# A change to a kernel

A Trainium2 kernel in Tile. Each change is traced through the code before it is run; then its result is given, and at the end why.

## The inputs

From the reference program:

~~~python
D_MODEL = 1024
BATCH = 1
SEQ = 256
DEPTH = 2
CHUNK = 64
N_A_LAYERS = max(1, DEPTH // 2)
N_B_LAYERS = DEPTH - N_A_LAYERS
GLA_HEADS = 4
GLA_DK = D_MODEL // 2 // GLA_HEADS
GLA_DV = D_MODEL // GLA_HEADS
GLA_GATE_RANK = 16
GLA_GATE_TAU = 16.0
GLA_HK = GLA_HEADS * GLA_DK
GLA_HV = GLA_HEADS * GLA_DV
GLA_IN = 2 * GLA_HK + 2 * GLA_HV + GLA_GATE_RANK
DIFF_HEADS = 8
DIFF_DH = D_MODEL // (2 * DIFF_HEADS)
DIFF_DV = 2 * DIFF_DH
DIFF_QK = DIFF_HEADS * DIFF_DH
Q_BLOCK = 128
REL_BUCKETS = 32
REL_MAX_DIST = 128
MOE_GROUPS = 4
MOE_EXPERTS_PER_GROUP = 4
MOE_EXPERTS = MOE_GROUPS * MOE_EXPERTS_PER_GROUP
MOE_TOPK = 2
MOE_FF = D_MODEL // 2
DEEPNORM_ALPHA = (2.0 * DEPTH) ** 0.25
DEEPNORM_BETA = (8.0 * DEPTH) ** -0.25
LN_EPS = 1e-5
NEG_INF = -1e30
D_CONV = 256
CONV_GROUPS = 4
CONV_WIDTH = 3
D_GMLP = 256
GMLP_HEADS = 4
GMLP_HEAD_DIM = D_GMLP // GMLP_HEADS
GMLP_CHUNK = 128
HEAD_DIM = 64
NSA_HEADS = 8
NSA_KV_HEADS = 2
NSA_GROUP = NSA_HEADS // NSA_KV_HEADS
def setup_inputs(seed=0):
    out = dict(first_inputs(seed))
    for name, value in second_inputs(seed + 1).items():
        if name != "x":
            out[name + "_2"] = value
    return out
def setup_inputs(seed=0):
    import zlib
    import numpy as np
    out = dict(_drawn_inputs(seed))
    spreads = {}
    factors = {'b_lam_k1': 8.0, 'b_lam_q2': 8.0, 'b_g_sub': 3.939, 'ck_b1_2': 2.935}
    for name, (base, spread) in spreads.items():
        noise = np.random.default_rng([zlib.crc32(name.encode()), seed]).standard_normal(out[name].shape)
        drawn = base * np.exp(spread * noise) if base else spread * noise
        out[name] = jnp.asarray(drawn.astype(out[name].dtype))
    for name, factor in factors.items():
        out[name] = (out[name] * factor).astype(out[name].dtype)
    return out
~~~

## The kernel

This version passes the check below. Parts that the changes do not touch are left out, as marked.

~~~python
import math
from contextlib import ExitStack
import concourse.bass as bass
import concourse.tile as tile
from concourse import mybir
from concourse.masks import make_identity
from concourse._compat import with_exitstack
F32 = mybir.dt.float32
F32R = mybir.dt.float32r
I32 = mybir.dt.int32
AF = mybir.ActivationFunctionType
ALU = mybir.AluOpType
AX = mybir.AxisListType.X
PSUM = bass.MemoryType.PSUM
DRAM = bass.MemoryType.DRAM
P = 128
T = 256
D = 1024
NK = D // P
# ... lines 20 to 23 left out
UNIT = 2048
HL = 4
RAW = 5
# ... lines 27 to 36 left out
def block_kernel(ctx: ExitStack, tc: tile.TileContext, A: dict, out: bass.AP, stop=None, cap=CAP):
    nc = tc.nc
    V, S, G, PE = nc.vector, nc.scalar, nc.gpsimd, nc.tensor
    def pool(stack, **kw):
        return stack.enter_context(tc.tile_pool(**kw))
    def phase_pool(stack, name, bufs=1):
        return pool(stack, name=name, bufs=bufs, reuse_waits="tile")
    const = pool(ctx, name="const", bufs=1)
    stream = pool(ctx, name="stream", bufs=1)
    base = pool(ctx, name="base", bufs=1)
    tiny = pool(ctx, name="tiny", bufs=2)
# ... lines 48 to 50 left out
    def nm(s):
        uid[0] += 1
        return f"{s}_{uid[0]}"
    def ps(tag):
        return psum.tile([P, 512], F32, tag=tag, name=nm(tag), bufs=4 if tag == "acc" else 2)
    next_unit = [0]
    behind = []
    def unit():
        u = next_unit[0]
        next_unit[0] += 1
        if u == 0:
            r = first
        else:
            r = stream.tile([P, UNIT], F32, tag="raw", name=f"raw{u}", bufs=RAW)
            nc.sync.dma_start(r, A["wts"][u])
        hi = stream.tile([P, UNIT], F32R, tag="hi", name=f"hi{u}", bufs=HL)
        lo = stream.tile([P, UNIT], F32R, tag="lo", name=f"lo{u}", bufs=HL)
        for c in range(2):
            s = slice(c * UNIT // 2, (c + 1) * UNIT // 2)
            for ins in split(hi[:, s], lo[:, s], r[:, s]):
                queue_behind(ins)
        return hi, lo
# ... lines 73 to 79 left out
        PE.matmul(o, lh, rh, start=start, stop=False)
        PE.matmul(o, lh, rl, start=False, stop=False)
        PE.matmul(o, ll, rh, start=False, stop=stop)
# ... lines 83 to 86 left out
    x32 = base.tile([P, NK, T], F32, tag="x32", name="x32_0")
    first = stream.tile([P, UNIT], F32, tag="raw", name="raw0", bufs=RAW)
# ... lines 89 to 91 left out
    ident = const.tile([P, P], F32, name="ident")
# ... lines 93 to 103 left out
    V.tensor_scalar(upper, jp, 0.0, None, op0=ALU.is_gt)
# ... lines 105 to 107 left out
    V.tensor_scalar(lower64, jp, 0.0, None, op0=ALU.is_lt)
# ... lines 109 to 114 left out
    V.tensor_scalar(mask_ge, jp, 0.0, None, op0=ALU.is_ge)
# ... lines 116 to 119 left out
    for qb in range(2):
# ... lines 121 to 123 left out
    V.tensor_scalar(cmp_neg, cmp_end, 0.0, NEG, op0=ALU.is_gt, op1=ALU.mult)
    cmp_01 = const.tile([P, 2, 15], F32, name="cmp_01")
    V.tensor_scalar(cmp_01, cmp_end, 0.0, None, op0=ALU.is_le)
# ... lines 127 to 139 left out
    def new_pair():
        return (base.tile([P, NK, T], F32R, tag="xh", name=nm("xh")),
                base.tile([P, NK, T], F32R, tag="xl", name=nm("xl")))
# ... lines 143 to 149 left out
    class LN:
        def __init__(self, gb, accs=None, scale=1.0):
# ... lines 152 to 181 left out
        def transposed(self, tb, r, put):
            for q in range(2):
                pt = ps("acc")
# ... lines 185 to 203 left out
    def mm_B(o, x, u, cb, tb=None):
# ... lines 205 to 217 left out
    def out_proj(y, us, tb, accs):
        ts_ = slice(tb * P, tb * P + P)
        for n, (wh, wl) in enumerate(us):
            for kb in range(2):
                k = n * 2 + kb
                for h in range(2):
                    s = slice(kb * 1024 + h * 512, kb * 1024 + h * 512 + 512)
                    mm3(accs[h], y[0][:, k, ts_], y[1][:, k, ts_], wh[:, s], wl[:, s], k == 0, k == NK - 1)
    def rows_to_T(r, y, tb, k0, nk, tags):
        for q in range(0, nk, 4):
            n = min(4, nk - q)
            pt = ps(tags[(q // 4) % len(tags)])
            for i in range(n):
                PE.transpose(pt[:, i * P:(i + 1) * P], r[:, (q + i) * P:(q + i + 1) * P], ident)
            sl = (slice(None), slice(k0 + q, k0 + q + n), slice(tb * P, tb * P + P))
            split(y[0][sl], y[1][sl], pt[:, :n * P].rearrange("p (a b) -> p a b", a=n))
    def gla():
        with ExitStack() as st:
# ... lines 236 to 238 left out
            for q in range(4):
                sl = (slice(None), slice(q * 2, q * 2 + 2), slice(None))
                split(x[0][sl], x[1][sl], x32[sl])
            wlr = c.tile([P, NK, 16], F32, name="wlr")
# ... lines 243 to 249 left out
            us = [unit(), unit()]
            pk = [ps("acc"), ps("acc")]
# ... lines 252 to 254 left out
            pl = ps("ma")
            for k in range(NK):
                PE.matmul(pl[:16, :T], wlr[:, k, :], x32[:, k, :], start=k == 0, stop=k == NK - 1)
            S.copy(lrT[0:16, :], pl[:16, :T])
            v = c.tile([P, 2, D], F32, name="v")
            def values(h):
                us = [unit(), unit()]
                po = [ps("ma"), ps("mb")]
# ... lines 263 to 265 left out
                for tb in range(2):
                    S.copy(v[:, tb, h * 512:(h + 1) * 512], po[tb])
            la = c.tile([P, 2, 512], F32, name="la")
            kd = c.tile([P, 2, 512], F32, name="kd")
            y = c.tile([P, 2, D], F32, name="y")
            zs = y[:, 0, :].rearrange("p (a b) -> p a b", a=2)
            t = y[:, 1, :].rearrange("p (a b) -> p a b", a=2)
            for tb in range(2):
                z = ps("acc")
# ... lines 275 to 278 left out
            S.activation(t, t, AF.Exp, scale=-1.0)
            S.activation(t, t, AF.Ln, bias=1.0)
            for tb in range(2):
                V.scalar_tensor_tensor(la[:, tb, :], zs[:, tb, :], 0.0, t[:, tb, :], op0=ALU.min, op1=ALU.subtract)
            for tb in range(2):
                after = ps("acc")
                PE.matmul(after, lower64, la[:, tb, :], start=True, stop=True)
                S.activation(kd[:, tb, :], after, AF.Exp, scale=1.0 / 16.0)
                V.tensor_tensor(kd[:, tb, :], pk[tb], kd[:, tb, :], op=ALU.mult)
            dec = c.tile([P, 4, 4], F32, name="dec")
            pd = ps("acc")
# ... lines 290 to 293 left out
            S.activation(dec.rearrange("p a b -> p (a b)"), pd[:, :16], AF.Exp, scale=1.0 / 16.0)
# ... lines 295 to 298 left out
            for i in range(2):
                u = unit()
                for cb in range(2):
                    o = ps(("ma", "mb")[cb])
                    mm_B(o, x, u, cb)
                    S.mul(qT[:, i * 2 + cb, :], o[:, :T], 128.0 ** -0.5)
# ... lines 305 to 308 left out
            gn = c.tile([P, D], F32, name="gn")
            row_bcast(S, gn, A["a_g_norm"], 0, D)
            gb = load_gb()
            bias_part(1)
            sg = c.tile([P, 2, D], F32, name="sg")
            ur = [unit() for _ in range(4)]
            prev = None
            po = {}
            def norm(tb):
                ss = tiny.tile([P, 4], F32, tag="ss", name=nm("ss"))
                rs = tiny.tile([P, 4], F32, tag="rs4", name=nm("rs4"))
                for h in range(4):
                    sl = slice((h % 2) * 256, (h % 2) * 256 + 256)
                    scr = w.tile([P, 256], F32, tag="scr", name=nm("scr"))
                    S.activation(scr, po[tb][h // 2][:, sl], AF.Square, scale=1.0 / 16.0, accum_out=ss[:, h:h + 1])
                rsqrt(rs, ss, 4)
                V.tensor_tensor(sg[:, tb, :], sg[:, tb, :], gn, op=ALU.mult)
                for h in range(4):
                    sl = slice((h % 2) * 256, (h % 2) * 256 + 256)
                    V.scalar_tensor_tensor(y[:, tb, h * 256:(h + 1) * 256], po[tb][h // 2][:, sl], rs[:, h:h + 1],
                                           sg[:, tb, h * 256:(h + 1) * 256], op0=ALU.mult, op1=ALU.mult)
            for ch in range(4):
                tb, half = divmod(ch, 2)
                pt = slice(half * 64, half * 64 + 64)
                if half == 0:
                    po[tb] = [ps("acc"), ps("acc")]
                cur = w.tile([P, 4, 256], F32, tag="state", name=nm("state"))
                for hp in range(2):
                    pkv = ps(("ma", "mb")[hp])
                    for i in range(2):
                        h = hp * 2 + i
                        PE.matmul(pkv[:, i * 256:(i + 1) * 256], kd[pt, tb, h * P:(h + 1) * P],
                                  v[pt, tb, h * 256:(h + 1) * 256], start=True, stop=True)
                    if ch == 0:
                        V.tensor_copy(cur[:, hp * 2:hp * 2 + 2, :].rearrange("p a b -> p (a b)"), pkv)
                    else:
                        for i in range(2):
                            h = hp * 2 + i
                            V.scalar_tensor_tensor(cur[:, h, :], prev[:, h, :], dec[:, h, ch:ch + 1],
                                                   pkv[:, i * 256:(i + 1) * 256], op0=ALU.mult, op1=ALU.add)
                o = ps("acc")
# ... lines 350 to 352 left out
                for h in range(4):
                    PE.matmul(po[tb][h // 2][pt, (h % 2) * 256:(h % 2) * 256 + 256],
# ... lines 355 to 358 left out
            yT = new_pair()
            us = [unit() for _ in range(4)]
            accs = []
            for tb in range(2):
                rows_to_T(y[:, tb, :], yT, tb, 0, NK, ("ma", "mb"))
                accs.append([ps("acc"), ps("acc")])
                out_proj(yT, us, tb, accs[tb])
            return LN(gb, accs), scratch, router
    def moe(layer, ln, wr, rb):
        XX = new_pair()
        xT = base.tile([P, NK, T], F32, tag="x32", name=nm("x32"))
        Xr = [[t[:, tb * 4:(tb + 1) * 4, :].rearrange("p a b -> p (a b)") for tb in range(2)] for t in XX]
        with ExitStack() as st:
# ... lines 372 to 384 left out
            def first_max(eq, val, mx):
                m = tiny.tile([P, 1], F32, tag="fm", name=nm("fm"))
                V.tensor_scalar(eq, val, mx, None, op0=ALU.is_equal)
                V.tensor_tensor(eq, eq, rev, op=ALU.mult)
                V.reduce_max(m, eq, axis=AX)
                V.tensor_scalar(eq, eq, m, None, op0=ALU.is_equal)
            routed = {}
            def route(tb):
                pl = ps("ma")
                for k in range(NK):
                    PE.matmul(pl[:, :20], xT[:, k, tb * P:(tb + 1) * P], wr[:, k, :], start=k == 0, stop=k == NK - 1)
                lg = c.tile([P, 20], F32, name=nm("lg"))
                V.tensor_tensor(lg, pl[:, :20], rb, op=ALU.add)
                gmax = c.tile([P, 1], F32, name=nm("gmax"))
                V.reduce_max(gmax, lg[:, 0:4], axis=AX)
                first_max(oh[:, tb, :], lg[:, 0:4], gmax)
                pp = ps("mb")
                for t in range(tb + 1):
                    PE.matmul(pp[:, 0:4], upper if t == tb else ones, oh[:, t, :], start=t == 0, stop=t == tb)
                V.scalar_tensor_tensor(posp[:, tb, :], pp[:, 0:4], 1.0, oh[:, tb, :], op0=ALU.add, op1=ALU.mult)
# ... lines 405 to 407 left out
            def weigh(tb):
# ... lines 409 to 414 left out
                ge, gs, es, pr, tmp = t4("ge"), t1("gs"), t4("es"), t4("pr"), c.tile([P, 4, 4], F32, name=nm("tmp"))
                V.tensor_scalar(ge, lg[:, 0:4], gmax, None, op0=ALU.subtract)
                V.tensor_tensor(tmp, lg[:, 4:20].rearrange("p (g e) -> p g e", g=4),
                                o[:, :, None].to_broadcast([P, 4, 4]), op=ALU.mult)
                V.reduce_sum(es, tmp.rearrange("p g e -> p e g"), axis=AX)
                emax, ss = t1("emax"), t1("es_s")
                V.reduce_max(emax, es, axis=AX)
                V.tensor_scalar(pr, es, emax, None, op0=ALU.subtract)
                for a, t in ((ge, gs), (pr, ss)):
                    G.tensor_tensor(a, base_e, a, op=ALU.pow)
                    V.reduce_sum(t, a, axis=AX)
                    V.reciprocal(t, t)
                V.tensor_scalar(pr, pr, ss, None, op0=ALU.mult)
                m1, m2, oh1, oh2, pr2 = t1("m1"), t1("m2"), t4("oh1"), t4("oh2"), t4("pr2")
                V.reduce_max(m1, pr, axis=AX)
                first_max(oh1, pr, m1)
                V.scalar_tensor_tensor(pr2, oh1, -2.0, pr, op0=ALU.mult, op1=ALU.add)
                V.reduce_max(m2, pr2, axis=AX)
                first_max(oh2, pr2, m2)
                V.tensor_tensor(oh1, oh1, oh2, op=ALU.add)
                V.tensor_tensor(m1, m1, m2, op=ALU.add)
                V.reciprocal(m1, m1)
                V.tensor_tensor(gs, gs, m1, op=ALU.mult)
                V.tensor_tensor(pr, pr, oh1, op=ALU.mult)
                V.tensor_scalar(pr, pr, gs, None, op0=ALU.mult)
                V.tensor_tensor(comb[:, tb], o[:, :, None].to_broadcast([P, 4, 4]),
                                pr[:, None, :].to_broadcast([P, 4, 4]), op=ALU.mult)
            def group_weights(Pg, g, tag, bank="acc"):
# ... lines 443 to 448 left out
            def group_PT(Pg, tag, bank="acc"):
                p = ps(bank)
                for tb in range(2):
                    PE.transpose(p[:, tb * P:(tb + 1) * P], Pg(tb).bitcast(F32), ident)
                PT = w.tile([P, T], F32R, tag="PT" + tag, name=nm("PT"))
                S.copy(PT, p[:, :T])
                return PT
            def gather(Pg, banks=("acc", "acc")):
                res = [w.tile([P, NK, P], F32R, tag=f"xg{i}", name=nm("xg")) for i in range(2)]
                for q in range(2):
                    for i in range(2):
# ... lines 460 to 466 left out
                        if i == 0:
                            S.copy(dst, p)
# ... lines 469 to 471 left out
            def y_parts(yacc, yh, yl):
                for h in range(2):
                    sl = slice(h * 512, (h + 1) * 512)
                    split(yh[:, sl], yl[:, sl], yacc[h])
                return yh, yl
            def y_tile():
                t = base.tile([P, 2, D], F32R, tag="x32", name=nm("yhl"))
                return t[:, 0, :], t[:, 1, :]
            def scatter(PT, yh, yl, banks=("acc", "acc")):
                res = []
                for tb in range(2):
                    res.append([ps(banks[h]) for h in range(2)])
                    for h in range(2):
                        sl = slice(h * 512, (h + 1) * 512)
# ... lines 486 to 488 left out
            def add(res):
                for tb in range(2):
                    for h in range(2):
                        sl = slice(h * 512, (h + 1) * 512)
                        V.tensor_tensor(ax[:, tb, sl], ax[:, tb, sl], res[tb][h], op=ALU.add)
            def hidden_T(h):
                p = ps("acc")
                for i in range(4):
                    PE.transpose(p[:, i * P:(i + 1) * P], h[:, i * P:(i + 1) * P], ident)
# ... lines 498 to 505 left out
            def down(e, hh, hl, PT):
                if e % 4 == 0:
                    ycur[0] = [ps("acc"), ps("acc")]
                for n in range(2):
                    dh, dl = unit()
# ... lines 511 to 513 left out
                    for fb, half in order:
                        f = n * 2 + fb
                        s = slice(fb * 1024 + half * 512, fb * 1024 + half * 512 + 512)
                        mm3(ycur[0][half], hh[:, f, :], hl[:, f, :], dh[:, s], dl[:, s],
                            e % 4 == 0 and f == 0, e % 4 == 3 and f == 3)
                if e % 4 == 3 and PT is not None:
                    add(scatter(PT, *y_parts(ycur[0], *y_tile())))
            def GU(xg, tag, us=None):
                o = ps(tag)
                for half in range(2):
                    wh, wl = us[half] if us else unit()
                    for kk in range(4):
                        k = half * 4 + kk
                        s = slice(kk * 512, kk * 512 + 512)
                        mm3(o, xg[0][:, k, :], xg[1][:, k, :], wh[:, s], wl[:, s], k == 0, k == NK - 1)
# ... lines 529 to 535 left out
            u0 = [unit(), unit()]
            for tb in range(2):
                with tc.high_priority(200):
                    r = ln.rows(tb)
                    act = ln.transposed(tb, r, lambda sl, p: S.copy(xT[sl], p))
# ... lines 541 to 550 left out
            for e in range(16):
# ... lines 552 to 554 left out
                pg_ = GU(xg, "ma", None if e else u0)
                if e == 0:
# ... lines 557 to 559 left out
                    pc = ps("acc")
                    for tb in range(2):
                        PE.matmul(pc[:, 0:4], ones, oh[:, tb, :], start=tb == 0, stop=tb == 1)
                    V.reduce_max(cnt, pc[:, 0:4], axis=AX)
# ... lines 564 to 571 left out
                pu_ = GU(xg, "mb")
# ... lines 573 to 584 left out
            with tc.If(n_max > cap):
                for g in range(4):
                    Pf = c.tile([P, 2, P], F32R, tag="Pf", name=nm("Pf"))
                    io2 = w.tile([P, P], F32, tag="h", name=nm("io2"))
                    V.tensor_scalar(io2, io, float(cap), None, op0=ALU.add)
# ... lines 590 to 592 left out
                    xg = gather(Pg, ("ma", "mb"))
                    cs = group_weights(Pg, g, "f", "ma")
                    PT = group_PT(Pg, "f", "mb")
                    x32g = c.tile([P, NK, P], F32, tag="x32g", name=nm("x32g"))
                    V.tensor_tensor(x32g, xg[0].bitcast(F32), xg[1].bitcast(F32), op=ALU.add)
                    yacc = [ps("acc"), ps("acc")]
                    for e in range(g * 4, g * 4 + 4):
                        gu = []
                        for which in range(2):
                            o = ps(("ma", "mb")[which])
                            src = (A["moe_w_gate"], A["moe_w_up"])[which]
                            for k in range(NK):
                                wt = c.tile([P, D], F32, tag="wt", name=nm("wt"))
                                nc.sync.dma_start(wt[:, :512], src[layer, e, k * P:(k + 1) * P, :])
                                PE.matmul(o, x32g[:, k, :], wt[:, :512], start=k == 0, stop=k == NK - 1)
                            gu.append(o)
# ... lines 609 to 612 left out
                        p = ps("ma")
                        for i in range(4):
                            PE.transpose(p[:, i * P:(i + 1) * P], h[:, i * P:(i + 1) * P], ident)
                        hT = w.tile([P, 4, P], F32, tag="sg", name=nm("hTf"))
                        V.tensor_copy(hT.rearrange("p a b -> p (a b)"), p)
                        for f in range(4):
                            wt = c.tile([P, D], F32, tag="wt", name=nm("wt"))
                            nc.sync.dma_start(wt, A["moe_w_down"][layer, e, f * P:(f + 1) * P, :])
                            for half in range(2):
                                PE.matmul(yacc[half], hT[:, f, :], wt[:, half * 512:(half + 1) * 512],
                                          start=e % 4 == 0 and f == 0, stop=e % 4 == 3 and f == 3)
                    t = [w.tile([P, D], F32R, tag=f"xg{i}", name=nm("yf")) for i in range(2)]
                    add(scatter(PT, *y_parts(yacc, *t), ("ma", "mb")))
            accs = scatter(pend[2], *y)
        return LN(gb, accs)
    def rel_bias():
        scratch = dram.tile([P, 8, 384], F32, name="bias_dram")
        c = base.tile([32, 2048], F32, tag="gb", name="relb")
        tab, oneh = c[:, 0:8], c[:, 512:896]
        tabb = c[:, 1024:2048].rearrange("p (h q) -> p h q", h=8)
        tc.keep_in_program_order(S.dma_start(tab, A["rel_table"]))
        S.dma_start(oneh, A["buckets"])
        V.tensor_copy(tabb, tab[:, :, None].to_broadcast([32, 8, P]))
        def part(half):
            rr = base.tile([P, 4, 384], F32, tag="x32", name=nm("rr"))
            for i in range(4):
                p = ps(("ma", "mb")[i % 2])
                PE.matmul(p[:, :384], tabb[:, half * 4 + i, :], oneh, start=True, stop=True)
                S.copy(rr[:, i, :], p[:, :384])
            S.dma_start(scratch[:, half * 4:half * 4 + 4, :], rr)
        return scratch, part
    def diff(scratch, ln):
        x, ln_step = ln_to_T(ln)
        with ExitStack() as st:
            c = phase_pool(st, "diff")
            w = phase_pool(st, "diffw", 2)
            Tb = c.tile([P, 8, 256], F32, name="Tb")
            S.dma_start(Tb, bass.AP(tensor=scratch.tensor, offset=scratch.offset + 127,
                                    ap=[[8 * 384 - 1, P], [384, 8], [1, 256]]))
            qk = [c.tile([P, 4, T], F32, name=f"qk{i}") for i in range(4)]
            wTs = c.tile([P, 8, 3, P], F32, name="wTs")
            v = c.tile([P, 2, D], F32, name="v")
            def proj_v(h, lead=None):
                us = [unit(), unit()]
                for tb in range(2):
                    if lead:
                        lead(tb)
                    o = ps("acc")
                    for half in range(2):
                        mm_A(o, x, us[half], tb, half)
                    S.copy(v[:, tb, h * 512:(h + 1) * 512], o)
            proj_v(0, ln_step)
            V.memset(Tb[0:64, :, 192:256], NEG)
            lm = c.tile([P, 4, 64], F32, name="lm")
            for i, n in enumerate(("b_lam_q1", "b_lam_k1", "b_lam_q2", "b_lam_k2")):
                row_bcast(S, lm[:, i, :], A[n], 0, 64)
            lsum = c.tile([P, 2], F32, name="lsum")
            for i in range(2):
                lsc = w.tile([P, 64], F32, tag="lsc", name=nm("lsc"))
                V.scalar_tensor_tensor(lsc, lm[:, 2 * i, :], 1.0, lm[:, 2 * i + 1, :], op0=ALU.mult, op1=ALU.mult,
                                       accum_out=lsum[:, i:i + 1])
            S.activation(lsum, lsum, AF.Exp)
            lam = c.tile([P, 1], F32, name="lam")
            V.tensor_tensor(lam, lsum[:, 0:1], lsum[:, 1:2], op=ALU.subtract)
            V.tensor_scalar(lam, lam, LAMBDA_INIT, None, op0=ALU.add)
            gsub = c.tile([P, P], F32, name="gsub")
            row_bcast(S, gsub, A["b_g_sub"], 0, P)
            V.tensor_scalar(gsub, gsub, 1.0 - LAMBDA_INIT, None, op0=ALU.mult)
            def proj_qk(i, j, cb, u):
# ... lines 682 to 730 stand in the diff
                o = ps("acc")
# ... lines 732 to 747 stand in the diff
                        PE.matmul(pos_[h // 4][:, (h % 4) * P:(h % 4 + 1) * P], wTs[:, h, qb + kb, :],
                                  v[:, kb, h * P:(h + 1) * P], start=kb == 0, stop=kb == qb)
                for hq in range(2):
                    ss = tiny.tile([P, 4], F32, tag="ss", name=nm("ss"))
                    rs = tiny.tile([P, 4], F32, tag="rs4", name=nm("rs4"))
                    for i in range(4):
                        scr = w.tile([P, P], F32, tag="scr", name=nm("scr"))
                        S.activation(scr, pos_[hq][:, i * P:(i + 1) * P], AF.Square, scale=128.0 ** -0.5,
                                     accum_out=ss[:, i:i + 1])
# ... lines 757 to 778 stand in the diff
        x, ln_step = ln_to_T(ln)
        with ExitStack() as st:
            w = phase_pool(st, "ffn", 2)
            nf = 2 * FF_PAIRS
            def h_pair(f):
                return (w.tile([P, T], F32R, tag="hh", name=nm("hh"), bufs=4),
                        w.tile([P, T], F32R, tag="hl", name=nm("hl"), bufs=4))
            def down(f, hT, dw, tb):
                fb = f % 2
                for h in range(2):
                    s = slice(fb * 1024 + h * 512, fb * 1024 + h * 512 + 512)
                    mm3(accs[tb][h], hT[0][:, tb * P:(tb + 1) * P], hT[1][:, tb * P:(tb + 1) * P],
                        dw[0][:, s], dw[1][:, s], f == 0, f == nf - 1)
            def rows_gu(ug, uu, tb):
                pg, pu = ps("ma"), ps("mb")
                mm_A(pg, x, ug, tb)
                mm_A(pu, x, uu, tb)
                sg = w.tile([P, 256], F32, tag="sg", name=nm("sg"))
                S.activation(sg, pg[:, :256], AF.Silu)
                h = w.tile([P, 256], F32, tag="h", name=nm("h"))
                V.tensor_tensor(h, pu[:, :256], sg, op=ALU.mult)
                return h
            def rows_T(h, hTs, tb, tag):
                pt = ps(tag)
                ts_ = slice(tb * P, tb * P + P)
                for fb in range(2):
                    PE.transpose(pt[:, fb * P:(fb + 1) * P], h[:, fb * P:(fb + 1) * P], ident)
                for fb in range(2):
                    split(hTs[fb][0][:, ts_], hTs[fb][1][:, ts_], pt[:, fb * P:(fb + 1) * P])
            ug, uu = unit(), unit()
            hs = []
            for tb in range(2):
                ln_step(tb)
                hs.append(rows_gu(ug, uu, tb))
            gb = load_gb()
            accs = [[ps("acc") for _ in range(2)] for _ in range(2)]
            hTs = [h_pair(0), h_pair(1)]
            dw = unit()
            for tb in range(2):
                rows_T(hs[tb], hTs, tb, ("ma", "mb")[tb])
            todo = [(fb, hTs[fb], dw) for fb in range(2)]
            for pair in range(1, FF_PAIRS - 1):
                ug, uu = unit(), unit()
                dw = None
                for fb in range(2):
                    f = pair * 2 + fb
                    pg, pu = ps("ma"), ps("mb")
                    mm_B(pg, x, ug, fb)
                    mm_B(pu, x, uu, fb)
                    sg = w.tile([P, T], F32, tag="sg", name=nm("sg"))
                    S.activation(sg, pg[:, :T], AF.Silu)
                    h = w.tile([P, T], F32, tag="h", name=nm("h"))
                    V.tensor_tensor(h, pu[:, :T], sg, op=ALU.mult)
                    hT = h_pair(f)
                    split(hT[0], hT[1], h)
                    if dw is None:
                        dw = unit()
                    todo.append((f, hT, dw))
                    while len(todo) > 1:
                        a = todo.pop(0)
                        for tb in range(2):
                            down(*a, tb)
            ug, uu = unit(), unit()
            dw = unit()
            f = nf - 2
            hTs = [h_pair(f), h_pair(f + 1)]
            for tb in range(2):
                h = rows_gu(ug, uu, tb)
                while todo:
                    a = todo.pop(0)
                    for t in range(2):
                        down(*a, t)
                rows_T(h, hTs, tb, ("ma", "mb")[tb])
                for fb in range(2):
                    down(f + fb, hTs[fb], dw, tb)
            return LN(gb, accs, 0.5)
    def mixer(l, ln):
        x, ln_step = ln_to_T(ln)
        with ExitStack() as st:
# ... lines 858 to 860 left out
            for i in range(2):
                w1.append(base.tile([P, 16, P], F32, tag=("x32", "gb")[i], name=nm("w1")))
# ... lines 863 to 866 left out
            wgl = c.tile([P, NK, 24], F32, name="wgl")
            S.dma_start(wgl, A["gate_w"][l])
            glw2 = c.tile([P, 2, NK, P], F32R, tag="early", name="glw")
# ... lines 870 to 884 left out
            uv, ug = unit(), unit()
            for tb in range(2):
                ln_step(tb)
                o = ps("ma")
                mm_A(o, x, uv, tb)
                S.copy(vv[:, tb, :], o[:, :256])
                o = ps("mb")
# ... lines 892 to 894 left out
            uc = unit()
            kxs = []
            for i in range(2):
                o = ps(("ma", "mb")[i])
                mm_B(o, x, uc, i)
                kx = w.tile([P, 16, 31], F32, tag="pr", name=nm("kx"), bufs=4)
                for par in range(2):
                    for g in range(2):
# ... lines 903 to 905 left out
                        S.copy(d[:, 8:16, :], s[:, :, 1:16])
                V.tensor_copy(kx[:, :, 30:31], pcol[:, i * 16:(i + 1) * 16][:, :, None])
                kxs.append(kx)
            uT = c.tile([P, 2, T], F32, name="uT")
            kT = c.tile([P, 2, T], F32, name="kT")
            uu = unit()
            for i in range(2):
                o = ps("acc")
                mm_B(o, x, uu, i)
                S.activation(uT[:, i, :], o[:, :T], AF.Gelu_apprx_tanh)
            uk = unit()
            for cb in range(2):
                o = ps("acc")
                mm_B(o, x, uk, cb)
                S.copy(kT[:, cb, :], o[:, :T])
            hc = []
            for i in range(2):
                p = ps(("ma", "mb")[i])
                for lp in range(16):
                    PE.matmul(p[:, :31], w1[i][:, lp, :], kxs[i][:, lp, :], start=lp == 0, stop=lp == 15)
                b1 = tiny.tile([P, 1], F32, tag="b1", name=nm("b1"))
                V.tensor_tensor(b1, p[:, 30:31], pcol[:, 32 + i:33 + i], op=ALU.add)
                hci = c.tile([P, 30], F32, name=f"hc{i}")
                S.activation(hci, p[:, :30], AF.Gelu_apprx_tanh, bias=b1)
                hc.append(hci)
            gt = c.tile([P, 2, 8, 3], F32, name="gt")
            p = ps("acc")
            for k in range(NK):
                mm3(p[:, :T], glw[0][:, k, :], glw[1][:, k, :], x[0][:, k, :], x[1][:, k, :], k == 0, k == NK - 1)
            gT = c.tile([32, T], F32, name="gT")
            S.activation(gT, p[0:32, :T], AF.Tanh, scale=0.5)
            p = ps("acc")
            for tb in range(2):
                PE.transpose(p[:, tb * 32:(tb + 1) * 32], gT[:, tb * P:(tb + 1) * P], ident[0:32, 0:32])
            V.tensor_scalar(gt.rearrange("p t h b -> p t (h b)"),
                            p[:, :64].rearrange("p (t e) -> p t e", t=2)[:, :, 0:24], 0.5, 0.5,
                            op0=ALU.mult, op1=ALU.add)
            for tb in range(2):
                bst = tiny.tile([P, 6], F32, tag="bst1", name=nm("bst1"))
                mv = tiny.tile([P, 2], F32, tag="mv", name=nm("mv"))
                rs = tiny.tile([P, 1], F32, tag="rstd", name=nm("rstd"))
# ... lines 947 to 949 left out
                V.scalar_tensor_tensor(vg[:, tb, :], vg[:, tb, :], mv[:, 0:1], gmb[:, 0, :],
                                       op0=ALU.subtract, op1=ALU.mult)
                V.scalar_tensor_tensor(vg[:, tb, :], vg[:, tb, :], rs, gmb[:, 1, :], op0=ALU.mult, op1=ALU.add)
            kcT = c.tile([P, 15], F32, name="kcT")
            p = ps("ma")
# ... lines 955 to 959 left out
            p = ps("mb")
# ... lines 961 to 967 left out
            for i in range(2):
                u = unit()
                for cb in range(2):
                    o = ps("acc")
                    mm_B(o, x, u, cb)
                    S.copy(qT[:, i * 2 + cb, :], o[:, :T])
            held = {}
            conv4 = c.tile([P, 4, 2, T], F32, tag="early", name="conv")
            conv = [conv4[:, i] for i in range(3)]
            def fill_conv(i, cb):
                if cb == 0:
                    held["u"] = unit()
                o = ps("acc")
                mm_B(o, x, held["u"], cb)
                S.copy(conv[i][:, cb, :], o[:, :T])
            yb = c.tile([P, 2, T], F32, name="yb")
            def fill_gmlp():
                for hp in range(2):
                    p = ps("acc")
# ... lines 987 to 991 left out
                    V.tensor_tensor(yb[:, hp, :].rearrange("p (c q) -> p c q", c=2),
                                    p[:, :T].rearrange("p (c q) -> p c q", c=2),
                                    bsb[:, hp, None, :].to_broadcast([P, 2, P]), op=ALU.add)
                V.tensor_tensor(yb, yb, uT, op=ALU.mult)
            fills = [fill_gmlp]
            fills += [lambda i=i, cb=cb: fill_conv(i, cb) for i in range(3) for cb in range(2)]
            cTs = []
            def cmp_scores(qb):
# ... lines 1000 to 1002 left out
                for g in range(2):
                    pc = ps("ma")
# ... lines 1005 to 1007 left out
                    V.scalar_tensor_tensor(sc[:, g * 4:g * 4 + 4, :],
                                           pc[:, :60].rearrange("p (a b) -> p a b", a=4), 0.125,
                                           cmp_neg[:, qb, None, :].to_broadcast([P, 4, 15]),
                                           op0=ALU.mult, op1=ALU.add)
                m8 = tiny.tile([P, 8], F32, tag="m8", name=nm("m8"))
                V.reduce_max(m8, sc, axis=AX)
                V.tensor_tensor(sc, sc, m8[:, :, None].to_broadcast([P, 8, 15]), op=ALU.subtract)
                S.activation(sc, sc, AF.Exp)
                s8 = tiny.tile([P, 8], F32, tag="s8", name=nm("s8"))
                V.reduce_sum(s8, sc, axis=AX)
                V.reciprocal(s8, s8)
# ... lines 1019 to 1022 left out
            def cmp_T(cp):
                pt = ps("mb")
                for g in range(2):
                    PE.transpose(pt[:, g * P:(g + 1) * P], cp[:, g * 4:g * 4 + 4, :].rearrange("p a b -> p (a b)"), ident)
                cT = w.tile([P, 2, P], F32, tag="cT", name=nm("cT"))
                S.copy(cT.rearrange("p a b -> p (a b)"), pt[:, :T])
                return cT
            steps = []
            for qb in range(2):
                per = 512 // (P * (qb + 1))
                steps += [(qb, b, g, r0) for b in range(2) for g in range(2) for r0 in range(0, 4, per)]
            prs = {}
            def scores(n):
                qb, b, g, r0 = steps[n]
                nk = P * (qb + 1)
                per = 512 // nk
                ss = tiny.tile([P, 4], F32, tag="ssn", name=nm("ssn"), bufs=4)
                mx = tiny.tile([P, 4], F32, tag="mx4", name=nm("mx4"), bufs=4)
                pr = w.tile([P, 512], F32, tag="pr", name=nm("pr"), bufs=4)
                pr3 = pr.rearrange("p (a b) -> p a b", a=per)
                p = ps("ma")
                for i in range(per):
                    PE.matmul(p[:, i * nk:(i + 1) * nk], qT[g * 64:(g + 1) * 64, r0 + i, qb * P:(qb + 1) * P],
                              kT[g * 64:(g + 1) * 64, b, :nk], start=True, stop=True)
                V.scalar_tensor_tensor(pr3, p.rearrange("p (a b) -> p a b", a=per), 0.125,
                                       mask_causal[:, None, 256 - nk:].to_broadcast([P, per, nk]),
                                       op0=ALU.mult, op1=ALU.add)
                V.reduce_max(mx[:, :per], pr3, axis=AX)
                V.tensor_scalar(mx[:, :per], mx[:, :per], -1.0, None, op0=ALU.mult)
                for i in range(per):
                    S.activation(pr3[:, i, :], pr3[:, i, :], AF.Exp, bias=mx[:, i:i + 1], accum_out=ss[:, i:i + 1])
                V.reciprocal(ss[:, :per], ss[:, :per])
                h0 = g * 4 + r0
                V.tensor_tensor(ss[:, :per], ss[:, :per], gt[:, qb, h0:h0 + per, 1 + b], op=ALU.mult)
                V.tensor_tensor(pr3, pr3, ss[:, :per, None].to_broadcast([P, per, nk]), op=ALU.mult)
                prs[n] = pr
            def weights_T(n):
                pr = prs.pop(n)
                pt = ps("mb")
                for i in range(4):
                    PE.transpose(pt[:, i * P:(i + 1) * P], pr[:, i * P:(i + 1) * P], ident)
                pT = w.tile([P, 4, P], F32, tag="pT", name=nm("pT"), bufs=4)
                S.copy(pT.rearrange("p a b -> p (a b)"), pt)
                prs["T", n] = pT
            oacc = {}
            def values(n):
                qb, b, g, r0 = steps[n]
                per = 512 // (P * (qb + 1))
                pT = prs.pop(("T", n))
                if qb not in oacc:
                    oacc[qb] = ps("acc")
# ... lines 1074 to 1076 left out
                fin = n + 1 == len(steps) or steps[n + 1][0] != qb
                for i in range(per):
                    for kb in range(qb + 1):
                        h = g * 4 + r0 + i
                        PE.matmul(oacc[qb][:, h * 64:h * 64 + 64], pT[:, i * (qb + 1) + kb, :],
                                  vv[:, kb, b * P + g * 64:b * P + g * 64 + 64],
                                  start=False, stop=fin and i == per - 1 and kb == qb, skip_group_check=True)
            orow = base.tile([P, 2, 512], F32, tag="x32", name=nm("orow"))
            gb = load_gb()
            mix = {}
            def rows_out(qb):
                S.copy(orow[:, qb, :], oacc[qb])
                rows_to_T(orow[:, qb, :], mix["yT"], qb, 4, 4, ("mb",))
            def convolve():
# ... lines 1091 to 1093 left out
                for cb in range(2):
                    cw = lambda i: pcol[:, 34 + cb * 3 + i:35 + cb * 3 + i]
                    V.tensor_scalar(ya[:, cb, :], ha[:, cb, :], cw(2), None, op0=ALU.mult)
                    V.scalar_tensor_tensor(ya[:, cb, 1:], ha[:, cb, :T - 1], cw(1), ya[:, cb, 1:],
                                           op0=ALU.mult, op1=ALU.add)
                    V.scalar_tensor_tensor(ya[:, cb, 2:], ha[:, cb, :T - 2], cw(0), ya[:, cb, 2:],
                                           op0=ALU.mult, op1=ALU.add)
                V.tensor_tensor(ya, ya, ba, op=ALU.mult)
                yT = mix["yT"] = new_pair()
                split(yT[0][:, 0:2, :], yT[1][:, 0:2, :], ya)
                split(yT[0][:, 2:4, :], yT[1][:, 2:4, :], yb)
            cps = [cmp_scores(0)]
            NS = len(steps)
            for n in range(NS + 3):
                if n < NS:
                    scores(n)
                if n == 2:
                    cps.append(cmp_scores(1))
                if fills:
                    fills.pop(0)()
                if n in (1, 4):
                    cTs.append(cmp_T(cps[len(cTs)]))
                if 2 <= n < NS + 2:
                    weights_T(n - 2)
                if n >= 3:
                    values(n - 3)
                if n == 7:
                    convolve()
                    us = [unit() for _ in range(4)]
                    rows_out(0)
                    accs = [[ps("acc"), ps("acc")]]
                    out_proj(mix["yT"], us, 0, accs[0])
            rows_out(1)
            accs.append([ps("acc"), ps("acc")])
            out_proj(mix["yT"], us, 1, accs[1])
            return LN(gb, accs)
# ... lines 1130 to 1158 left out
def _layout(inputs):
# ... lines 1160 to 1174 left out
    def moe(l):
# ... lines 1176 to 1178 left out
        for e in range(16):
            units.extend([gw[e], uw[e]])
            if e:
                units.append(dw[e - 1])
        units.append(dw[15])
# ... lines 1184 to 1187 left out
    units.append(wv[0:2])
    for j in range(2):
        for p_ in parts:
            units.append(p_[j:j + 1])
    units += [wv[2:4], rows(g["b_w_out"][0])]
    moe(1)
    def ffn(n, l):
        gw, uw = cols(g[f"ffn{n}_gate_2"][l]), cols(g[f"ffn{n}_up_2"][l])
        dw = rows(g[f"ffn{n}_down_2"][l])
        units.append(np.stack([gw, uw, dw], 1).reshape(-1, P, UNIT))
    for l in range(2):
# ... lines 1199 to 1201 left out
        for s in (np.concatenate([w[:, 2176:2304], w[:, 2432:2560]], 1), w[:, 1024:1280],
# ... lines 1203 to 1205 left out
            units.append(cols(s))
        units.append(rows(g["w_out_2"][l]))
        ffn(2, l)
    flat = np.empty((N_UNITS, P, UNIT), np.float32)
    at = 0
    for blk in units:
        flat[at:at + blk.shape[0]] = blk
        at += blk.shape[0]
# ... lines 1214 to 1269 left out
~~~

## The check

Each version is built for the chip and then run in the instruction-level simulator with its race detector on. The run must end, and the outputs must be finite and agree with the reference within bounds. A version can fail by a data race, a semaphore race, a deadlock, NaN or inf, wrong values, a read of memory that it has not written, or a refusal by the build. The simulator fills memory that was never written with NaN and refuses most reads of bytes that still belong to an earlier tile. Tile gives a tile its slot at its first write; tiles of one tag take their slots in the order in which the code first writes them, while other ready work may be reordered; a deadlock over slots is found when the kernel is built.

## Change 1, to the kernel above

~~~diff
--- before.py
+++ after.py
@@ -682,49 +682,11 @@
                 o = ps("acc")
                 mm_B(o, x, u, cb)
                 S.copy(qk[i][:, j * 2 + cb, :], o[:, :T])
-            for i in range(4):
-                u = unit()
-                for cb in range(2):
-                    proj_qk(i, 0, cb, u)
-            prs = {}
-            def scores(h, qb):
-                blk, off = divmod(h, 2)
-                hs = slice(off * 64, off * 64 + 64)
-                nk = P * (qb + 1)
-                bias = Tb[:, h, 256 - nk:256]
-                pr = w.tile([P, 2, 256], F32, tag="pr", name=nm("pr"), bufs=4)
-                sm = tiny.tile([P, 2], F32, tag="sm", name=nm("sm"), bufs=4)
-                mx = tiny.tile([P, 2], F32, tag="mx", name=nm("mx"), bufs=4)
-                p = ps("ma")
-                for i in range(2):
-                    PE.matmul(p[:, i * 256:i * 256 + nk], qk[2 * i][hs, blk, qb * P:(qb + 1) * P],
-                              qk[2 * i + 1][hs, blk, :nk], start=True, stop=True)
-                for i in range(2):
-                    V.scalar_tensor_tensor(pr[:, i, :nk], p[:, i * 256:i * 256 + nk], 0.125, bias,
-                                           op0=ALU.mult, op1=ALU.add)
-                V.reduce_max(mx, pr[:, :, :nk], axis=AX)
-                V.tensor_scalar(mx, mx, -1.0, None, op0=ALU.mult)
-                for i in range(2):
-                    S.activation(pr[:, i, :nk], pr[:, i, :nk], AF.Exp, bias=mx[:, i:i + 1],
-                                 accum_out=sm[:, i:i + 1])
-                V.reciprocal(sm, sm)
-                V.tensor_tensor(sm[:, 1:2], sm[:, 1:2], lam, op=ALU.mult)
-                V.tensor_scalar(pr[:, 1, :nk], pr[:, 1, :nk], sm[:, 1:2], None, op0=ALU.mult)
-                V.scalar_tensor_tensor(pr[:, 0, :nk], pr[:, 0, :nk], sm[:, 0:1], pr[:, 1, :nk],
-                                       op0=ALU.mult, op1=ALU.subtract)
-                prs[h, qb] = pr
-            def weights_T(h, qb):
-                pr = prs.pop((h, qb))
-                pt = ps("mb")
-                for kb in range(qb + 1):
-                    PE.transpose(pt[:, kb * P:(kb + 1) * P], pr[:, 0, kb * P:(kb + 1) * P], ident)
-                S.copy(wTs[:, h, qb:qb + qb + 1, :].rearrange("p a b -> p (a b)"), pt[:, :P * (qb + 1)])
-            steps = [(hq * 4 + i, qb) for hq in range(2) for qb in range(2) for i in range(4)]
             held = {}
-            def fill_qk(i, cb):
+            def fill_qk(i, j, cb):
                 if cb == 0:
                     held["u"] = unit()
-                proj_qk(i, 1, cb, held["u"])
+                proj_qk(i, j, cb, held["u"])
             def fill_v(tb):
                 if tb == 0:
                     held["v"] = [unit(), unit()]
@@ -732,16 +694,56 @@
                 for half in range(2):
                     mm_A(o, x, held["v"][half], tb, half)
                 S.copy(v[:, tb, 512:1024], o)
-            fill = [lambda i=i, cb=cb: fill_qk(i, cb) for i in range(4) for cb in range(2)]
-            fill += [None, lambda: fill_v(0), None, None, lambda: fill_v(1)]
+            xs = base.tile([P, 2 * D], F32, tag="x32", name=nm("xs"))
+            waiting = [xs[:, 1024:1280], xs[:, 1280:1536], xs[:, 0:512], xs[:, 512:1024]]
+            sums = [c.tile([P, 2], F32, name=f"sum{n}") for n in range(4)]
+            prs = {}
+            def scores(hq, t, i):
+                qb, blk = t // 2, hq * 2 + t % 2
+                nk = P * (qb + 1)
+                if i == 0:
+                    pr, sm = waiting[t].rearrange("p (a b) -> p a b", a=2), sums[t]
+                else:
+                    pr = w.tile([P, 2, 256], F32, tag="pr", name=nm("pr"), bufs=4)[:, :, :nk]
+                    sm = tiny.tile([P, 2], F32, tag="sm", name=nm("sm"), bufs=4)
+                mx = tiny.tile([P, 2], F32, tag="mx", name=nm("mx"), bufs=4)
+                p = ps("ma")
+                for o in range(2):
+                    hs = slice(o * 64, o * 64 + 64)
+                    PE.matmul(p[:, o * nk:(o + 1) * nk], qk[2 * i][hs, blk, qb * P:(qb + 1) * P],
+                              qk[2 * i + 1][hs, blk, :nk], start=True, stop=True)
+                V.scalar_tensor_tensor(pr, p[:, :2 * nk].rearrange("p (a b) -> p a b", a=2), 0.125,
+                                       Tb[:, blk * 2:blk * 2 + 2, 256 - nk:], op0=ALU.mult, op1=ALU.add)
+                V.reduce_max(mx, pr, axis=AX)
+                V.tensor_scalar(mx, mx, -1.0, None, op0=ALU.mult)
+                for o in range(2):
+                    S.activation(pr[:, o, :], pr[:, o, :], AF.Exp, bias=mx[:, o:o + 1], accum_out=sm[:, o:o + 1])
+                V.reciprocal(sm, sm)
+                if i == 1:
+                    V.tensor_scalar(sm, sm, lam, None, op0=ALU.mult)
+                    for o in range(2):
+                        V.tensor_scalar(pr[:, o, :], pr[:, o, :], sm[:, o:o + 1], None, op0=ALU.mult)
+                        V.scalar_tensor_tensor(pr[:, o, :], waiting[t].rearrange("p (a b) -> p a b", a=2)[:, o, :],
+                                               sums[t][:, o:o + 1], pr[:, o, :], op0=ALU.mult, op1=ALU.subtract)
+                    prs[hq, t] = pr
+            def weights_T(hq, t):
+                pr = prs.pop((hq, t))
+                qb, blk = t // 2, hq * 2 + t % 2
+                pt = ps("mb")
+                n = 2 * (qb + 1)
+                for i in range(n):
+                    PE.transpose(pt[:, i * P:(i + 1) * P], pr[:, i // (qb + 1), (i % (qb + 1)) * P:(i % (qb + 1) + 1) * P],
+                                 ident)
+                S.copy(wTs[:, blk * 2:blk * 2 + 2, qb:qb + qb + 1, :],
+                       pt[:, :n * P].rearrange("p (a b c) -> p a b c", a=2, b=qb + 1))
             gb = load_gb()
             router = load_router(1)
-            y = base.tile([P, 2, D], F32, tag="x32", name=nm("y"))
             out = {}
             def rows_out(qb, banks):
                 if qb == 0:
                     out["yT"] = new_pair()
                     out["us"] = [unit() for _ in range(4)]
+                y = xs[:, (1 - qb) * D:(2 - qb) * D]
                 pos_ = [ps(t) for t in banks]
                 for h in range(8):
                     for kb in range(qb + 1):
@@ -757,22 +759,39 @@
                     rsqrt(rs, ss, 4)
                     for i in range(4):
                         h = hq * 4 + i
-                        V.scalar_tensor_tensor(y[:, qb, h * P:(h + 1) * P], pos_[hq][:, i * P:(i + 1) * P],
+                        V.scalar_tensor_tensor(y[:, h * P:(h + 1) * P], pos_[hq][:, i * P:(i + 1) * P],
                                                rs[:, i:i + 1], gsub, op0=ALU.mult, op1=ALU.mult)
-                rows_to_T(y[:, qb, :], out["yT"], qb, 0, NK, ("acc",))
+                rows_to_T(y, out["yT"], qb, 0, NK, ("acc",))
                 accs = [ps("acc"), ps("acc")]
                 out_proj(out["yT"], out["us"], qb, accs)
                 return accs
-            accs = []
-            for n in range(len(steps) + 2):
-                if n < len(steps):
-                    scores(*steps[n])
-                if n < len(fill) and fill[n]:
-                    fill[n]()
-                if n >= 2:
-                    weights_T(*steps[n - 2])
-                if n == 13:
-                    accs.append(rows_out(0, ("acc", "acc")))
+            for i in range(2):
+                for cb in range(2):
+                    fill_qk(i, 0, cb)
+            for t in range(4):
+                scores(0, t, 0)
+                fill_qk(2 + t // 2, 0, t % 2)
+            for t in range(4):
+                scores(0, t, 1)
+                fill_qk(t // 2, 1, t % 2)
+                if t >= 1:
+                    weights_T(0, t - 1)
+            for t in range(4):
+                scores(1, t, 0)
+                fill_qk(2 + t // 2, 1, t % 2)
+                if t == 0:
+                    weights_T(0, 3)
+            scores(1, 0, 1)
+            scores(1, 1, 1)
+            fill_v(0)
+            weights_T(1, 0)
+            scores(1, 2, 1)
+            fill_v(1)
+            weights_T(1, 1)
+            scores(1, 3, 1)
+            accs = [rows_out(0, ("acc", "acc"))]
+            weights_T(1, 2)
+            weights_T(1, 3)
             accs.append(rows_out(1, ("ma", "mb")))
             return LN(gb, accs), router
     def ffn(ln):
~~~

### Trace

1. The hunks.
- Hunk 1: removes the opening `proj_qk(i, 0, cb, u)` loop, the old `scores`, `weights_T` and `steps`. `fill_qk` gains `j`.
- Hunk 2: adds `xs` (tag "x32", [P, 2048]), `waiting` (four views of `xs`) and `sums` (four [P, 2] tiles). The new `scores(hq, t, i)` handles one softmax branch `i` for two heads, with both matmuls into one `ps("ma")`. The new `weights_T` handles two heads through `ps("mb")`. The tile `y` is dropped, and `y` becomes a view of `xs`.
- Hunk 3: `y` is indexed without `qb`. A hand-written schedule replaces the loop.

2. The new score matmuls. The lines are `p = ps("ma")`, then for `o` in 0, 1: `hs = slice(o * 64, o * 64 + 64)` and `PE.matmul(p[:, o * nk:(o + 1) * nk], qk[2 * i][hs, blk, ...], qk[2 * i + 1][hs, blk, :nk], start=True, stop=True)`. First call, `scores(0, 0, 0)`: qb = 0, blk = 0, nk = 128. For o = 0 the operands lie on partitions 0 to 63 and the output is `p[:, 0:128]`. For o = 1 the operands lie on partitions 64 to 127 and the output is `p[:, 128:256]`. At t = 2, nk = 256 and the outputs are columns 0:256 and 256:512. `p` is [P, 512] fp32, 2 KiB per partition, one bank. Both outputs cover all 128 partitions, so all four quadrants are shared.

3. Do the two matmuls use different row tiles? The Trainium skill, "TensorE: Matmul & The Clock Gate", states that the row of the tile position comes from the partition where `lhsT` and `rhs` start in SBUF. It also states that matmuls in distinct row groups run concurrently, starting a few nanoseconds apart. So o = 0 is the row tile at 0, o = 1 the row tile at 64, and they are adjacent on the TensorE queue. The same page gives program order for starts and ends, which does not keep the two write streams from overlapping.

4. Is the shared bank allowed? The Trainium skill, "PSUM — Partial Sum Buffer", states that different row tiles cannot access one bank at the same time and that software must synchronise them. It reports the collision error for two such writes into one bank and quadrant, and a different address in the bank does not help. Does anything order the pair? The second matmul reads nothing that the first writes, and the columns are disjoint. Tile gives two TensorE instructions queue order only. The new `scores` holds no wait, barrier or manual dependency between them. The removed `scores` computed `hs` once from `off`, so both matmuls into one `p` started at the same partition, and the next head took a new `ps("ma")`. That separation went with the removed block. The conflict stands, in all 16 calls, first in `scores(0, 0, 0)`.

5. Order of weight units. The layout gives `wv[0:2]`, then for j = 0, 1 the four parts, then `wv[2:4]`, then the output rows. The new calls of `unit()`, each at cb = 0, run: (i, j) = (0,0), (1,0); first loop t = 0 gives (2,0), t = 2 gives (3,0); second loop (0,1), (1,1); third loop (2,1), (3,1). Then `fill_v(0)` takes two units and `rows_out(0)` four. The sequence matches the layout. Each cb = 1 call follows its cb = 0 call before `held["u"]` is replaced.

6. Who writes `qk` before each read? `scores(0, t, 0)` reads `qk[0]`, `qk[1]` at blk 0 and 1, written by the opening loop. `scores(0, t, 1)` reads `qk[2]`, `qk[3]` at blk 0 and 1; the last write is `fill_qk(3, 0, 1)` at t = 3 of the first loop. `scores(1, t, 0)` reads blk 2 and 3 of `qk[0]`, `qk[1]`, filled in the second loop. `scores(1, 0, 1)` follows `fill_qk(3, 1, 1)`. No read precedes its write.

7. `waiting` and `sums`. Widths are 256, 256, 512, 512, equal to 2·nk for t = 0 to 3. The ranges 1024:1280, 1280:1536, 0:512 and 512:1024 are disjoint. `scores(0, t, 0)` writes them, `scores(0, t, 1)` reads them, `scores(1, t, 0)` overwrites after that read, and Tile tracks the write-after-read. `sums[t]` is written column by column by `accum_out` and inverted in place.

8. Does `y` overwrite live `waiting` data? `rows_out(0)` has `y = xs[:, 1024:2048]`, which covers `waiting[0]` and `waiting[1]`, last read in `scores(1, 0, 1)` and `scores(1, 1, 1)`. `rows_out(1)` has `y = xs[:, 0:1024]`, which covers `waiting[2]` and `waiting[3]`, last read in `scores(1, 3, 1)`, traced before either. Each `y` is written for h = 0 to 7, columns 0:1024, before `rows_to_T` reads it. The reuse is sound.

9. Values. For i = 1: `pr = e2 · lam / s2`, then `waiting · (1/s1) − pr`, the same difference as the old code. The bias `Tb[:, blk * 2:blk * 2 + 2, 256 - nk:]` gives head blk·2 + o to row o, matching old `divmod(h, 2)`. In `weights_T` at t = 2, n = 4, and i = 0 to 3 maps to (head, kb) = (0,0), (0,1), (1,0), (1,1); the copy goes to `wTs[:, blk*2:blk*2+2, 1:3, :]`, which `wTs[:, h, qb + kb, :]` reads. At t = 0, n = 2 and the slot is 0:1. Each `start=True` clears bits only, and nothing accumulates in `p`. The transposes read all 128 partitions, so no row tiles arise there.

10. Reads in `rows_out`. qb = 0 needs `wTs` slot 0 from `weights_T(0,0)`, `(0,1)`, `(1,0)`, `(1,1)`, and `v[:, 0, 512:1024]` from `fill_v(0)`; all are traced earlier. qb = 1 needs `(0,2)`, `(0,3)`, `(1,2)`, `(1,3)` and `fill_v(1)`, also earlier.

11. Slots. Tag "pr" has 4 buffers; at most two are live in the second loop, and in the tail `(1,2)` and `(1,3)` wait across `rows_out(0)`. Tag "mb" has 2: `weights_T(1,2)` and `(1,3)` are drained by copies that need nothing from `rows_out(1)`. `xs` is 8 KiB per partition, the size of the old `y`, but its first write now falls in `scores(0, 0, 0)`. The previous holder of "x32" at that point is set at the end of `moe`, in lines that are left out. The four `sums` tiles add little space; the pool totals cannot be formed.

12. Weighing. Steps 5 to 10 close for unit order, unwritten reads and values, and step 11 shows no slot cycle in the printed lines. The fault of step 4 is structural: two matmuls from row tiles 0 and 64 write one PSUM bank back to back with only queue order between them, on every schedule, from the first `scores` call. The forecast is failure by a PSUM bank conflict, a data race.

Verdict before the run: it fails with a data race (chance of passing: 22 in 100).

### Result

The version failed with a data race.

~~~text
PsumBankConflict: PSUM bank conflict (core 0): PE WRITE(ma_838_5505) and the earlier PE WRITE(ma_838_5505) both use PSUM bank 5, partitions 0-31, and nothing orders them: the earlier instruction is PE instruction #2098 and engine PE is only synchronized with PE instructions through #2073. PSUM collision: two Tensor Engine matmuls from different row tiles (stationary operands at SBUF partitions 0 and 64, tiling mode 64x128) write the same PSUM bank quadrant (partitions 0-127 and 0-127) without ordering. The PE array runs different row tiles of one tiling mode concurrently; on trn2 this is NRT error 1004 (PSUM_COLLISION) at 4 or more fp32 columns per matmul and silently wrong sums at 1-2 columns.
Prior Instruction I-5506 :  PE Matmult wait:S[Activation_49]>=390 out=[dt.float32@ma_838_5505_set:[[512, 128], [1, 128]]] in=[dt.float32@qk1_5222_set:[[1024, 64], [1, 128]], dt.float32@qk0_5221_set:[[1024, 64], [1, 128]]] start_tensor_calc=True stop_tensor_calc=True tile_size=(64, 128) tile_position=(0, 0) 
Current Instruction I-5507 :  PE Matmult out=[dt.float32@ma_838_5505_set+128:[[512, 128], [1, 128]]] in=[dt.float32@qk1_5222_set+65536:[[1024, 64], [1, 128]], dt.float32@qk0_5221_set+65536:[[1024, 64], [1, 128]]] start_tensor_calc=True stop_tensor_calc=True tile_size=(64, 128) tile_position=(64, 0)  update:S[PE_49]+=2
~~~

## Trying a fix

Step 4 found it: I-5506 and I-5507 are the `o = 0` and `o = 1` matmuls of one `scores` call, starting at SBUF partitions 0 and 64. Both write `ma_838_5505`, bank 5, at columns 0 and 128. Each head needs its own bank.

~~~diff
--- before.py
+++ after.py
@@ -708,11 +708,11 @@
                     sm = tiny.tile([P, 2], F32, tag="sm", name=nm("sm"), bufs=4)
                 mx = tiny.tile([P, 2], F32, tag="mx", name=nm("mx"), bufs=4)
-                p = ps("ma")
                 for o in range(2):
                     hs = slice(o * 64, o * 64 + 64)
-                    PE.matmul(p[:, o * nk:(o + 1) * nk], qk[2 * i][hs, blk, qb * P:(qb + 1) * P],
+                    p = ps("ma")
+                    PE.matmul(p[:, :nk], qk[2 * i][hs, blk, qb * P:(qb + 1) * P],
                               qk[2 * i + 1][hs, blk, :nk], start=True, stop=True)
-                V.scalar_tensor_tensor(pr, p[:, :2 * nk].rearrange("p (a b) -> p a b", a=2), 0.125,
-                                       Tb[:, blk * 2:blk * 2 + 2, 256 - nk:], op0=ALU.mult, op1=ALU.add)
+                    V.scalar_tensor_tensor(pr[:, o, :], p[:, :nk], 0.125,
+                                           Tb[:, blk * 2 + o, 256 - nk:], op0=ALU.mult, op1=ALU.add)
                 V.reduce_max(mx, pr, axis=AX)
                 V.tensor_scalar(mx, mx, -1.0, None, op0=ALU.mult)
~~~

Each head's scores now sit in their own `ma` tile, and a slot is reused only after its Vector read, so the two row tiles never share a bank unordered. PSUM stays at 4 + 2 + 2 banks. One `scores` call takes both `ma` slots, but its own Vector instructions drain them, so no slot cycle appears. The remaining risk is a fault that the collision hid, likely around the earlier first write of `xs` or unit order; steps 5 to 10 argue against it. Chance of passing: 88 in 100.

The patched version passed the check.

The run confirms that a bank per head ends the collision; it was not run on a chip. It cures the fault and keeps the two-head softmax and the schedule. It gives up the single Vector instruction that added both heads' bias: each head has its own now. One call takes both `ma` slots, and each is free again once its own Vector instruction has read it. The forecast says "steps 5 to 10 argue against" trouble from the earlier write of `xs`; step 11 had left its previous holder open.

## Why change 1 failed

The rule comes from the Trainium skill, "PSUM — Partial Sum Buffer": different row tiles may not write one bank at the same time, and software must order them. The kernel before the change computed `hs` once per call, from `off`, so both matmuls into one `p` shared a row tile.

By the skill page a chip would be harmed too: at 128 columns per matmul it gives error 1004 (not run).

The trace in hindsight. The forecast was right. Steps 2 to 4 decided it, and they hold. Step 5 took the order of `parts` and the units of `rows_out` from partly left-out layout lines. Step 11 left the previous holder of "x32" open. The build succeeded, so no slot deadlock existed in the failing version. The patched version leaves `xs`, `waiting`, `sums` and the schedule untouched and passes, so none of them fails the check.

To carry over. When a change puts several matmuls that contract over fewer than 128 partitions into one PSUM bank, check the start partition of each operand: matmuls from different row tiles of one tiling mode that write the same quadrants of one bank need their own PSUM tiles or an explicit order, since queue order on TensorE does not separate them. Matmuls of one row tile may share the bank, as they did before the change.
